# A change to a kernel

A Trainium2 kernel in raw Bass. Each change is traced through the code before it is run; then its result is given, and at the end why.

## The inputs

From the reference program:

~~~python
D_MODEL = 1024
BATCH = 1
SEQ = 256
DEPTH = 2
N_A = DEPTH // 2
N_B = DEPTH - N_A
N_META = 16
POOL_WINDOWS = (2, 4, 8, 16)
N_POOL_GROUPS = len(POOL_WINDOWS)
POOL_GROUP_DIM = D_MODEL // N_POOL_GROUPS
MAX_WINDOW = max(POOL_WINDOWS)
N_HEADS = 8
QK_NOPE_DIM = 128
QK_ROPE_DIM = 64
V_HEAD_DIM = 128
Q_LORA_RANK = 384
KV_LORA_RANK = 256
ROPE_THETA = 10000.0
ATTN_SCALE = (QK_NOPE_DIM + QK_ROPE_DIM) ** -0.5
Q_BLOCK = 128
N_EXPERT_GROUPS = 4
EXPERTS_PER_GROUP = 8
N_EXPERTS = N_EXPERT_GROUPS * EXPERTS_PER_GROUP
TOP_K_IN_GROUP = 2
D_EXPERT = 256
MOE_GROUP_ROWS = 256
RMS_EPS = 1e-6
NEG_INF = -1e30
D_FF = 2816
NORM_EPS = 1e-6
NSA_HEADS = 8
NSA_KV_HEADS = 2
NSA_GROUP = NSA_HEADS // NSA_KV_HEADS
NSA_HEAD_DIM = 64
CMP_BLOCK = 32
CMP_STRIDE = 16
SEL_BLOCK = 64
SEL_TOPK = 16
WINDOW = 512
FORCE_SCORE = 1e4
SSD_HEADS = 16
SSD_HEAD_DIM = 64
SSD_D_INNER = SSD_HEADS * SSD_HEAD_DIM
SSD_GROUPS = 2
SSD_STATE = 128
SSD_CONV = 4
SSD_CHUNK = 128
SSD_NORM_EPS = 1e-5
def setup_inputs(seed=0):
    out = dict(first_inputs(seed))
    for name, value in second_inputs(seed + 1).items():
        if name != "x":
            out[name + "_2"] = value
    return out
def setup_inputs(seed=0):
    import zlib
    import numpy as np
    out = dict(_drawn_inputs(seed))
    spreads = {}
    factors = {'b_q_norm': 3.362,
     'router_g_bias': 3.202,
     'a_cmp_pe_k_2': 191.128,
     'a_cmp_pe_v_2': 8.0,
     'c_w1_2': 8.0,
     'c_w2_2': 8.0,
     'c_ln_b_2': 5.739,
     'c_k_k_2': 7.438}
    for name, (base, spread) in spreads.items():
        noise = np.random.default_rng([zlib.crc32(name.encode()), seed]).standard_normal(out[name].shape)
        drawn = base * np.exp(spread * noise) if base else spread * noise
        out[name] = __import__('jax').numpy.asarray(drawn.astype(out[name].dtype))
    for name, factor in factors.items():
        out[name] = (out[name] * factor).astype(out[name].dtype)
    return out
~~~

## The kernel

This version passes the check below. Parts that the changes do not touch are left out, as marked.

~~~python
import math
from contextlib import ExitStack
import numpy as np
import concourse.bass as bass
from concourse import mybir
F32 = mybir.dt.float32
F32R = mybir.dt.float32r
ALU = mybir.AluOpType
ACT = mybir.ActivationFunctionType
AX = mybir.AxisListType.X
P = 128
D = 1024
KT = D // P
SEQ = 256
N_META = 16
L1 = SEQ + N_META
Q_TILES_1 = [(0, 128), (128, 128), (256, 16)]
NEG = -1e30
EPS = [1e-6, 1e-5, 64e-5, 4e-6]
# ... lines 20 to 30 left out
N_EXP = N_GROUPS * PER_GROUP
TURNS = N_EXP // 4
D_EXP = 256
# ... lines 34 to 38 left out
HD = 64
CMP_BLOCK = 32
# ... lines 41 to 58 left out
C_ID, C_ONE, C_CAUSAL, C_TRI, C_ROT, C_HEAD = 0, 128, 256, 384, 512, 640
# ... lines 60 to 112 left out
UNIT = 2048
# ... lines 114 to 147 left out
    gu = np.concatenate([g, u], axis=2)
# ... lines 149 to 153 left out
    gu = np.concatenate([g, u], axis=4)
    dn = np.asarray(down).reshape(TURNS, 4, D_EXP // P, P, 2, 512).transpose(0, 4, 2, 3, 1, 5)
# ... lines 156 to 164 left out
    first = [np.concatenate([i[f"a_cmp_w1_{kind}_2"][0].reshape(CMP_BLOCK, HD, HD).transpose(1, 0, 2).reshape(HD, -1)] * 2) for kind in "kv"]
# ... lines 166 to 226 left out
    for layer in range(2):
# ... lines 228 to 251 left out
        self.sem = nc.alloc_semaphore(name)
# ... lines 253 to 256 left out
    def at(self, n):
        return self.sem, self.base + n
    def one(self):
        self.given += 1
        return self.sem, 1
# ... lines 262 to 271 left out
        self.units, at = [], {}
# ... lines 273 to 286 left out
        self.slot, self.before, self.turn = [], [], []
# ... lines 288 to 302 left out
    def free(self, u, at):
        self.freed_by[u] = at
    def arrived(self, u):
        return self.loaded[self.slot[u]], 16 * self.turn[u]
    def buf(self, u):
        _, _, rows, n = self.units[u]
        if self.slot[u] < SLOTS:
            return self.W[0:rows, self.slot[u], 0:n]
        if self.slot[u] < SLOTS + EXTRA:
            return self.extra[0:rows, self.slot[u] - SLOTS, 0:n]
        return self.borrowed[self.slot[u] - SLOTS - EXTRA][0][0:rows, 0:n]
# ... lines 314 to 335 left out
        self.sq = nc.alloc_sbuf_tensor("sq", [P, KT, L1], F32)
        self.rs = nc.alloc_sbuf_tensor("rs", [P, 2, L1], F32)
# ... lines 338 to 340 left out
        self.ps = nc.alloc_psum_tensor("ps", [P, 8, 512], F32)
        self.small = nc.alloc_sbuf_tensor("small", [P, 8], F32)
        self.eps = nc.alloc_sbuf_tensor("eps", [P, len(EPS)], F32)
        self.dve_step, self.act_step = Signal(nc, "dve_step"), Signal(nc, "act_step")
    def sig(self, name):
        if name not in self.signals:
            self.signals[name] = self.spare.pop() if self.spare else Signal(self.nc, name)
        return self.signals[name].begin()
# ... lines 349 to 356 left out
    def con(self, at, n=P):
        return self.cst[:, at:at + n]
    def col(self, name, i=0, n=1):
        at = VEC_AT[name] + i
        return self.vec[:, at:at + n]
def link(eng, signal, instruction):
    instruction.then_inc(*signal.one())
    eng.wait_ge(*signal.now())
# ... lines 365 to 367 left out
        self.name, self.x, self.store, self.T, self.token_tiles, self.by, self.after, self.onto = name, x, store, T, tiles, by, after, onto
# ... lines 369 to 377 left out
        self.K, self.group = K, group
        self.loads = [(g, b) for g in group for b in range(len(g.loads))]
    def run(self, before, banks=8):
        K, nc, S = self.K, self.K.nc, self.K.stream
        made = K.sig("lin_made")
        stored = {"vector": K.sig("lin_stored_v"), "scalar": K.sig("lin_stored_s")}
        units = [S.take(g.name, b) for g, b in self.loads]
# ... lines 385 to 447 left out
def pool_mixer(K):
    nc, I, S = K.nc, K.ins, K.stream
    gt = KT // POOL_G
    band_unit, w_unit = S.take("pool_band"), S.take("pool_w")
    with ExitStack() as ctx:
# ... lines 453 to 465 left out
        eps_set, squared_a, squared_v, rooted, inverse = (K.sig(n) for n in ("eps_set", "squared", "squared_v", "rooted", "inverse"))
        scaled, mixed, stored_a, stored_v, made = (K.sig(n) for n in ("scaled", "mixed", "tile_stored_a", "tile_stored", "tile_made"))
# ... lines 468 to 513 left out
        def _(act):
            eps = K.eps[:, EPS.index(1e-6):EPS.index(1e-6) + 1]
# ... lines 516 to 553 left out
            def add(g):
                for m in range(g * gt, (g + 1) * gt):
                    dve.wait_ge(*made.at(m + 1))
                    nc.vector.scalar_tensor_tensor(out=K.h[:, m], in0=K.ps[:, m, 0:L1], scalar=K.col("a_scale", m),
                                                   in1=K.h[:, m], op0=ALU.mult, op1=ALU.add)
# ... lines 559 to 567 left out
def first_of(dve, K, mask, score, top):
    nc, n = K.nc, mask.shape[2]
    iota = K.con(C_IOTA + 8 - n, n).rearrange("p (a n) -> p a n", a=1).to_broadcast([P, 3, n])
    link(dve, K.dve_step, nc.vector.tensor_tensor(score, mask, iota, ALU.mult))
# ... lines 572 to 577 stand in the diff
        def sb(name, shape, dt=F32):
            return ctx.enter_context(nc.sbuf_tensor(f"{name}_{layer}", shape, dt))
        gate, pos = sb("gate", [P, 3, N_EXP]), sb("pos", [P, 3, N_EXP])
        count = sb("count", [1, 1], mybir.dt.int32)
        xh, xl, xr = sb("xh", [P, 2, D], F32R), sb("xl", [P, 2, D], F32R), sb("xr", [REST, D], F32R)
        small = sb("small", [P, 3, 64])
        S.extra = sb("w_extra", [P, EXTRA, UNIT])
        counted, placed, priced = K.sig("counted"), K.sig("pos_ready"), K.sig("gates_ready")
        x_taken, xl_made = K.sig("x_taken"), K.sig("xl_made")
        routing = route(K, layer, ctx, gain, small, gate, pos, count, (xh, xl, xr), counted, placed, priced, x_taken, xl_made)
        flat = lambda buf: buf[:].rearrange("p k t -> p (k t)")
        S.borrowed = [(flat(K.sq), routing["squares_read"])]
        gu_done, dn_done = K.sig("experts_gu_done"), K.sig("experts_dn_done")
        gu, dn = {}, {}
        for what, j in MOE_ORDER:
            u = S.take(f"moe_{what}_{layer}", j)
            if what == "gu":
                gu[j] = u
                S.free(u, gu_done.at(j + 1))
            else:
# ... lines 598 to 604 stand in the diff
            S.advance(sp)
        @block.tensor
        def _(pe):
# ... lines 608 to 614 stand in the diff
                in_slots["tensor"](pe)
        @block.scalar
        def _(act):
# ... lines 618 to 624 stand in the diff
                in_slots["scalar"](act)
        @block.vector
# ... lines 627 to 636 left out
        S.extra, S.borrowed = None, []
def route(K, layer, ctx, gain, small, gate, pos, count, x, counted, placed, priced, x_taken, xl_made):
    nc, S_ = K.nc, K.stream
    nr = N_GROUPS + N_EXP
    xh, xl, xr = x
# ... lines 642 to 645 left out
    bias = S_.buf(unit)[:, KT * 64:]
# ... lines 647 to 649 left out
    scaled, squared, summed, rooted = K.sig("scaled"), K.sig("squared"), K.sig("summed"), K.sig("rooted")
# ... lines 651 to 707 left out
        eps = EPS.index(1e-6)
# ... lines 709 to 723 left out
    def vector(dve, build_first):
# ... lines 725 to 727 left out
        S = lambda a, b: small[:, :, a:b]
# ... lines 729 to 765 left out
        def low(half):
# ... lines 767 to 790 left out
        do(v.tensor_tensor(S(24, 32), S(48, 56), S(62, 63).to_broadcast([P, 3, 8]), ALU.mult))
        do(v.tensor_tensor(S(32, 40), S(32, 40), S(24, 32), ALU.add))
        v.tensor_tensor(groups(gate[:]), in_group(32), of_group, ALU.mult).then_inc(*priced.one())
        dve.wait_ge(*priced.now())
    return {"tensor": tensor, "scalar": scalar, "vector": vector, "squares_read": summed.at(1)}
def experts_in_slots(K, layer, ctx, gate, pos, x, placed, x_taken, xl_made, gu, dn, gu_done, dn_done):
    nc, S = K.nc, K.stream
    ET = D_EXP // P
    xh, xl, xr = x
    def sb(name, shape, dt=F32):
        return ctx.enter_context(nc.sbuf_tensor(f"{name}_{layer}", shape, dt))
    sel, selr = sb("sel", [P, 2, 2, P], F32R), sb("sel_rest", [REST, 2, P], F32R)
    of_quad, gate_of = sb("slot_gates", [P, 4]), sb("slot_gate", [P, 2, 1])
    xg = sb("xg", [P, 2, KT, P])
    spread = sb("spread", [P, 2, L1], F32R)
    sil, hid = sb("slot_sil", [P, 2, D_EXP]), sb("slot_hid", [P, 2, D_EXP])
    hidT = sb("slot_hidT", [P, 2, ET, P])
    yt = sb("slot_y", [P, 2, D], F32R)
    s = lambda name: Signal(nc, f"slot_{name}_{layer}")
    sel_made, gate_ready, x_made, xg_a, xg_v = s("sel"), s("gated"), s("x_made"), s("xg_a"), s("xg_v")
    spread_made, spread_taken = s("spread"), s("spread_out")
# ... lines 812 to 839 stand in the diff
            for t, (t0, tn) in enumerate(Q_TILES_1):
                mm = nc.tensor.matmul(K.ps[:, 3, 288:292], onehot[t], gate[0:tn, t, 4 * i:4 * i + 4], start=t == 0, stop=t == 2)
            mm.then_inc(spread_made.sem, 1)
        def gate_up(i, ks):
            for k in ks:
                pe.wait_ge(*S.arrived(gu[KT * i + k]))
                w = S.buf(gu[KT * i + k])
                for j in range(4):
                    R = slice(j * CAP, (j + 1) * CAP)
                    mm = nc.tensor.matmul(K.ps[R, i % 2, :], xg[:, i % 2, k, R], w[:, j * 512:(j + 1) * 512],
                                          start=k == 0, stop=k == KT - 1, tile_position=(0, j * CAP))
# ... lines 851 to 857 stand in the diff
        def down(i):
# ... lines 859 to 872 left out
        def by_token(i, ms):
            pe.wait_ge(y_split.sem, 2 * i + 1 + ms[0] // 4)
            pe.wait_ge(spread_taken.sem, i + 1)
            for m in ms:
                if KT * i + m >= 2:
                    pe.wait_ge(added.sem, KT * i + m - 1)
# ... lines 879 to 923 stand in the diff
                nc.scalar.activation(sil[:, (i - 1) % 2], K.ps[:, (i - 1) % 2, 0:D_EXP], ACT.Silu).then_inc(silu_made.sem, 1)
                for half in range(2):
                    act.wait_ge(*dn_done.at(4 * i - 2 + 2 * half))
                    if i >= 2:
                        act.wait_ge(back.sem, KT * (i - 2) + 4 * half + 4)
# ... lines 929 to 940 stand in the diff
        column = lambda ap, tn: ap.rearrange("p (e a) -> p e a", a=1).to_broadcast([tn, 4, CAP])
        def choose(i):
            if i >= 2:
                dve.wait_ge(spread_made.sem, i - 1)
# ... lines 945 to 950 left out
            last.then_inc(sel_made.sem, 1)
        def price(i):
            dve.wait_ge(spread_taken.sem, i + 1)
            v.tensor_tensor(of_quad[:], of_quad[:], K.con(C_QUAD, 4), ALU.mult).then_inc(gate_ready.sem, 1)
            dve.wait_ge(gate_ready.sem, 2 * i + 1)
# ... lines 956 to 962 stand in the diff
            dve.wait_ge(y_taken.sem, 2 * i + 1 + half)
            v.tensor_tensor(yt[:, 1, at], K.ps[:, 4 + half], yt[:, 0, at], ALU.subtract).then_inc(y_split.sem, 1)
        if first:
# ... lines 966 to 972 stand in the diff
                dve.wait_ge(silu_made.sem, i)
                v.scalar_tensor_tensor(out=hid[:, (i - 1) % 2], in0=sil[:, (i - 1) % 2], scalar=gate_of[:, (i - 1) % 2],
                                       in1=K.ps[:, (i - 1) % 2, D_EXP:2 * D_EXP], op0=ALU.mult, op1=ALU.mult).then_inc(hid_made.sem, 1)
                dve.wait_ge(hid_turned.sem, i)
                v.tensor_copy(hidT[:, (i - 1) % 2], K.ps[:, 2, 0:ET * P].rearrange("p (m c) -> p m c", m=ET)).then_inc(hidT_made.sem, 1)
# ... lines 978 to 981 left out
            if i:
# ... lines 983 to 985 left out
                for m in range(KT):
                    if (i, m) == (TURNS, 4):
# ... lines 988 to 997 stand in the diff
        return ctx.enter_context(nc.sbuf_tensor(f"{name}_{layer}", shape, F32))
# ... lines 999 to 1001 left out
    hid, sil = [tiles[ET * j:ET * (j + 1)] for j in range(4)], tiles[4 * ET:5 * ET]
# ... lines 1003 to 1005 left out
    silu_made, gated = sg("silu_made"), sg("gated")
    gate_up_ready = lambda i, j: (gu_made.sem, 3 * i + j + 1) if j < 3 else gu_done.at(KT * (i + 1))
# ... lines 1008 to 1014 stand in the diff
            mm = nc.tensor.transpose(K.ps[0:N_EXP, 7, t0:t0 + tn], gate[0:tn, i], K.cst[0:tn, C_ID:C_ID + tn])
        mm.then_inc(turned.sem, 1)
        pe.wait_ge(copied.sem, 1)
        def gate_up(i, j):
# ... lines 1019 to 1034 left out
        for n, (i, half, j, m) in enumerate(downs):
# ... lines 1036 to 1041 left out
            for k in range(ET):
# ... lines 1043 to 1046 left out
                if n % 16 == 15:
                    mm.then_inc(dn_done.sem, 1)
            if n % 16 < 15:
                mm.then_inc(d_made.sem, 1)
    def scalar(act):
        for e in range(N_EXP):
            act.wait_ge(*gate_up_ready(*divmod(e, 4)))
# ... lines 1054 to 1060 stand in the diff
            last = nc.vector.tensor_tensor(K.xn[:, k], K.xn[:, k], K.ps[:, 6, 0:L1], ALU.mult)
        last.then_inc(copied.sem, 1)
        def hidden(e):
            dve.wait_ge(gate_spread.sem, e + 1)
            dve.wait_ge(*gate_up_ready(*divmod(e, 4)))
            for m in range(ET):
                dve.wait_ge(silu_made.sem, ET * e + m + 1)
                nc.vector.tensor_tensor(sil[m], sil[m], K.ps[:, 7, 0:L1], ALU.mult).then_inc(gated.sem, 1)
                dve.wait_ge(gated.sem, ET * e + m + 1)
                nc.vector.tensor_tensor(hid[e % 4][m], sil[m], K.ps[:, 2 + m, 0:L1], ALU.mult).then_inc(hid_made.sem, 1)
        for n, (i, half, j, m) in enumerate(downs):
# ... lines 1072 to 1106 left out
def project_heads(K, oT):
    nc, S = K.nc, K.stream
    parts, half_unit, n = 3, UNIT // 2, KT // 2
    with ExitStack() as ctx:
# ... lines 1111 to 1114 left out
        units = [S.take("b_w_o", u) for u in range(n)]
        x_high, x_split, w_high, w_split, made = K.sig("x_high"), K.sig("x_split"), K.sig("w_high"), K.sig("w_split"), K.sig("lin_made")
# ... lines 1117 to 1154 left out
            def remainder(u, j):
                dve.wait_ge(*w_high.at(2 * u + j + 1))
                nc.vector.tensor_tensor(wl[:, u % parts, halves[j]], S.buf(units[u])[:, halves[j]], wh[:, u % parts, halves[j]],
                                        ALU.subtract).then_inc(*w_split.one())
# ... lines 1159 to 1179 left out
    nc, S = K.nc, K.stream
    units = [("head", h) for h in range(4)] + [("tail", 0)] + [("head", h) for h in range(4, 8)] + [("tail", 1)]
# ... lines 1182 to 1197 left out
        rs = K.rs[:, 1]
# ... lines 1199 to 1201 left out
        hk_made, hq_made, sq_made, summed, rooted = K.sig("hk_made"), K.sig("hq_made"), K.sig("squared"), K.sig("summed"), K.sig("rooted")
# ... lines 1203 to 1227 left out
            def down(unit_pair, m, x, bank):
                u, at, wide = unit_pair[m // 2], m % 2 * P, (256, P)[m // 2]
                pe.wait_ge(*S.arrived(u))
                for k in range(KT):
                    if x is hk and m == 0:
                        pe.wait_ge(*hk_made.at(k + 1))
                    mm = nc.tensor.matmul(K.ps[:, bank, 0:L1], S.buf(u)[:, k * wide + at:k * wide + at + P], x[:, k], start=k == 0, stop=k == KT - 1)
                return mm
# ... lines 1236 to 1478 left out
    def __init__(self, K, gain, factor, rows_at=4):
        self.K, self.gain, self.grow, self.rows_at = K, gain, factor ** -2, rows_at
        K.posts += 1
        sig = lambda name: K.sig(f"post_{name}_{K.posts % 2}")
# ... lines 1483 to 1492 left out
        nc, K = self.K.nc, self.K
# ... lines 1494 to 1499 left out
    def scalar(self, act):
        nc, K = self.K.nc, self.K
        eps = EPS.index(self.grow * 1e-6)
        for t in range(2):
            act.wait_ge(*self.made.at(t + 1))
            link(act, K.act_step, nc.scalar.activation(self.junk[:, t].rearrange("p (b n) -> p b n", b=2), self.bank(t), ACT.Square, accum_out=self.ss[:, 0, t:t + 1]))
            nc.scalar.activation(self.ss[:, 1, t:t + 1], self.ss[:, 0, t:t + 1], ACT.Sqrt, bias=K.eps[:, eps:eps + 1],
                                 scale=self.grow / D).then_inc(*self.squared.one())
            act.wait_ge(*self.inverse.at(t + 1))
            nc.scalar.activation(self.y[:, t, 512:], self.bank(t)[:, 1], ACT.Copy, scale=self.ss[:, 2, t:t + 1]).then_inc(*self.scaled_a.one())
    def vector(self, dve):
        nc, K = self.K.nc, self.K
        for t in range(2):
            dve.wait_ge(*self.squared.at(t + 1))
            nc.vector.reciprocal(self.ss[:, 2, t:t + 1], self.ss[:, 1, t:t + 1]).then_inc(*self.inverse.one())
            dve.wait_ge(*self.inverse.at(t + 1))
            nc.vector.tensor_scalar(self.y[:, t, 0:512], self.bank(t)[:, 0], self.ss[:, 2, t:t + 1], None, ALU.mult).then_inc(*self.scaled_v.one())
    def update(self, dve, k):
        nc, K = self.K.nc, self.K
# ... lines 1519 to 1523 left out
        self.K, self.post, self.free_at = K, post, post.rows_at
# ... lines 1525 to 1528 left out
    def tensor(self, pe):
        self.post.turn(pe, 1)
    def scalar(self, act):
        pass
# ... lines 1533 to 1538 left out
    def vector(self, dve, k):
        self.post.update(dve, k)
class AfterExperts:
    def __init__(self, K):
        self.K, self.free_at = K, 0
        self.squared_a, self.squared_v, self.summed = K.sig("norm_squared"), K.sig("norm_squared_v"), K.sig("norm_summed")
        self.rooted, self.inverse, self.made = K.sig("norm_rooted"), K.sig("norm_inverse"), K.sig("x_made")
# ... lines 1546 to 1550 left out
    def tensor(self, pe):
        K, nc = self.K, self.K.nc
        for k in range(KT):
            pe.wait_ge(*(self.squared_a, self.squared_v)[k % 2].at(k // 2 + 1))
            mm = nc.tensor.matmul(K.ps[:, 7, 0:L1], K.con(C_ONE), K.sq[:, k], start=k == 0, stop=k == KT - 1)
        mm.then_inc(*self.summed.one())
    def scalar(self, act):
        K, nc = self.K, self.K.nc
        for k in range(0, KT, 2):
            nc.scalar.activation(K.sq[:, k], K.h[:, k], ACT.Square).then_inc(*self.squared_a.one())
        act.wait_ge(*self.summed.at(1))
        nc.scalar.activation(K.rs[:, 0], K.ps[:, 7, 0:L1], ACT.Sqrt, bias=K.eps[:, 0:1], scale=1.0 / D).then_inc(*self.rooted.one())
    def gpsimd(self, pool):
        K, nc = self.K, self.K.nc
# ... lines 1565 to 1570 left out
        K, nc = self.K, self.K.nc
# ... lines 1572 to 1575 left out
    def vector(self, dve, k):
        K, nc = self.K, self.K.nc
        nc.vector.scalar_tensor_tensor(out=K.xn[:, k, 0:SEQ], in0=K.h[:, k, N_META:], scalar=K.col("final_norm", k), in1=K.rs[:, 1, N_META:],
                                       op0=ALU.mult, op1=ALU.mult).then_inc(*self.made.one())
class NormAfterPost:
    def __init__(self, K, post, gain, X):
        self.K, self.post, self.gain, self.X = K, post, gain, X
        self.squared, self.summed, self.rooted = K.sig("norm_squared"), K.sig("norm_summed"), K.sig("norm_rooted")
        self.inverse, self.made = K.sig("norm_inverse"), K.sig("x_made")
    def total(self):
        return self.K.ps[:, self.post.rows_at, 0:SEQ]
    def tensor(self, pe):
        K, nc = self.K, self.K.nc
        self.post.turn(pe, 1)
        for k in range(KT):
            pe.wait_ge(*self.squared.at(k + 1))
            mm = nc.tensor.matmul(self.total(), K.con(C_ONE), self.X[:, k], start=k == 0, stop=k == KT - 1)
        mm.then_inc(*self.summed.one())
    def scalar(self, act):
        K, nc = self.K, self.K.nc
        for k in range(KT):
            act.wait_ge(*self.post.updated.at(k + 1))
            nc.scalar.activation(self.X[:, k], K.h[:, k, 0:SEQ], ACT.Square).then_inc(*self.squared.one())
        act.wait_ge(*self.summed.at(1))
        nc.scalar.activation(K.rs[:, 0, 0:SEQ], self.total(), ACT.Sqrt, bias=K.eps[:, 0:1], scale=1.0 / D).then_inc(*self.rooted.one())
    def root(self, dve):
        K, nc = self.K, self.K.nc
# ... lines 1603 to 1608 left out
        K, nc = self.K, self.K.nc
        nc.vector.scalar_tensor_tensor(out=self.X[:, k], in0=K.h[:, k, 0:SEQ], scalar=self.gain[:, k:k + 1], in1=K.rs[:, 1, 0:SEQ],
                                       op0=ALU.mult, op1=ALU.mult).then_inc(*self.made.one())
    def vector(self, dve):
        self.root(dve)
        for k in range(KT):
            self.make(dve, k)
def ffn(K, name, g_in, g_out, entry):
    nc, S = K.nc, K.stream
    n_down = FF_T // 2
    parts = 4
    half_unit = UNIT // 2
    gate_at, down_at = entry.free_at, 4 - entry.free_at
    with ExitStack() as ctx:
        def sb(label, shape, dt=F32):
            return ctx.enter_context(nc.sbuf_tensor(f"{label}_{K.next()}", shape, dt))
        high, low = sb("ffn_wh", [P, parts, UNIT], F32R), sb("ffn_wl", [P, parts, UNIT], F32R)
# ... lines 1626 to 1628 left out
        part_low, z = sb("ffn_part_low", [P, 2, SEQ]), sb("ffn_z", [P, 2, 2, SEQ])
        sil, hid = sb("ffn_sil", [P, 2, SEQ]), sb("ffn_hid", [P, 2, SEQ])
        sq = K.sq[:, :, 0:SEQ]
# ... lines 1632 to 1647 stand in the diff
        @block.sync
        def _(sp):
            S.advance(sp)
        @block.tensor
        def _(pe):
            tile = lambda a, k: slice((a * KT + k) * P, (a * KT + k + 1) * P)
            def by_high(b, s, a, k):
                return nc.tensor.matmul(pair_of(b)[:, a], high[:, s, tile(a, k)], X[:, k], start=k == 0, stop=False)
# ... lines 1656 to 1681 stand in the diff
                    first, final = u == 0 and k == 0, u == n_down - 1 and k == 1
                    tok = slice(t * P, (t + 1) * P)
                    for half in range(2):
                        w = slice(k * D + half * 512, k * D + (half + 1) * 512)
                        out = K.ps[:, down_at + 2 * t + half, :]
                        nc.tensor.matmul(out, hidh[:, f, tok], high[:, s, w], start=first, stop=False)
                        nc.tensor.matmul(out, hidh[:, f, tok], low[:, s, w], start=False, stop=False)
# ... lines 1689 to 1702 stand in the diff
                if n < last - 1:
                    for t in range(2):
                        mm = down(i, n % parts, t)
                    mm.then_inc(*unit_done.one())
                    continue
# ... lines 1708 to 1714 stand in the diff
            post.turn(pe, 0)
        @block.scalar
        def _(act):
            def round_unit(n, part=None):
                act.wait_ge(*S.arrived(units[n]))
                if n >= parts:
                    act.wait_ge(*unit_done.at(n - parts + 1))
                at = slice(0, UNIT) if part is None else slice(part * half_unit, (part + 1) * half_unit)
                nc.scalar.copy(high[:, n % parts, at], S.buf(units[n])[:, at]).then_inc(*w_high.one())
# ... lines 1724 to 1731 left out
                    round_unit(k // 3, (1, 0, 1)[k // 2])
            for j in range(2):
# ... lines 1734 to 1762 stand in the diff
                    pool.wait_ge(*summed.at(j))
                nc.gpsimd.tensor_tensor(sq[:, 0:w], sq[:, 0:w], sq[:, w:2 * w], ALU.add).then_inc(*summed.one())
            entry.gpsimd(pool)
        @block.vector
        def _(dve):
            def split_tokens(k):
                dve.wait_ge(*x_high.at(k + 1))
# ... lines 1770 to 1784 stand in the diff
                if b >= 8:
                    dve.wait_ge(*unit_done.at(order["dn", (b - 8) // 2] + 1))
                dve.wait_ge(*silu_made.at(b + 1))
                nc.vector.tensor_tensor(hid[:, b % 2], sil[:, b % 2], z[:, b % 2, 1], ALU.mult).then_inc(*product.one())
                dve.wait_ge(*product.at(b + 1))
                nc.vector.tensor_copy(hidh[:, b % 8], hid[:, b % 2]).then_inc(*hid_high.one())
                dve.wait_ge(*hid_high.at(b + 1))
                nc.vector.tensor_tensor(hidl[:, b % 8], hid[:, b % 2], hidh[:, b % 8], ALU.subtract).then_inc(*hid_made.one())
                dve.wait_ge(*hid_made.at(b + 1))
            entry.vector_first(dve)
            entry.vector(dve, 0)
            for k in range(KT):
# ... lines 1797 to 1808 stand in the diff
            post.vector(dve)
    return post
TT = [(0, P), (P, P)]
def nsa_ssd(K, post, gain, post_gain):
# ... lines 1813 to 1816 left out
    with ExitStack() as outer:
        joined = outer.enter_context(nc.sbuf_tensor("joined", [P, 2, 512 + SSD_INNER], F32))
        with ExitStack() as ctx:
# ... lines 1820 to 1825 left out
            with ExitStack() as inner:
                qkv = inner.enter_context(nc.sbuf_tensor("qkv", [P, 8, SEQ], F32))
                xbc = inner.enter_context(nc.sbuf_tensor("xbc", [P, XBC // P, SEQ], F32))
# ... lines 1829 to 1842 left out
def branches(K, X, qkv, tv, xbc, z, cv, rows, dta, acs, joined):
    nc, S = K.nc, K.stream
    scale = HD ** -0.5
    NT = XBC // P
# ... lines 1847 to 1850 left out
    half = CMP_STRIDE
    units = [(b, v, g) for b in range(2) for v in range(NSA_KV) for g in range(NSA_GROUP)]
# ... lines 1853 to 1870 left out
        misc, first = S.take("cmp_misc"), [S.take("cmp_w1", j) for j in range(2)]
# ... lines 1872 to 2160 left out
    nc, S = K.nc, K.stream
# ... lines 2162 to 2168 left out
        w_high, w_split, row_done = K.sig("w_high"), K.sig("w_split"), K.sig("unit_done")
        units = [S.take(name, u) for u in range(n // 2)]
# ... lines 2171 to 2185 left out
            def add(f, t, half):
                out, tok, w = K.ps[:, 4 + 2 * t + half, :], slice(t * P, (t + 1) * P), slice(half * 512, (half + 1) * 512)
                s = f % parts
                nc.tensor.matmul(out, fh[:, f, tok], wh[:, s, w], start=f == 0, stop=False)
                nc.tensor.matmul(out, fl[:, f, tok], wh[:, s, w], start=False, stop=False)
                return nc.tensor.matmul(out, fh[:, f, tok], wl[:, s, w], start=False, stop=f == n - 1)
# ... lines 2192 to 2225 left out
            def remainder(f):
                dve.wait_ge(*w_high.at(f + 1))
                nc.vector.tensor_tensor(wl[:, f % parts], rows(f), wh[:, f % parts], ALU.subtract).then_inc(*w_split.one())
# ... lines 2229 to 2244 left out
    units = [(c, g, q) for c in range(2) for g in range(SSD_GROUPS) for q in range(2)]
# ... lines 2246 to 2261 left out
        xd_made, gated, rooted = K.sig("x_ready"), K.sig("gated"), K.sig("rooted")
# ... lines 2263 to 2465 left out
def rwkv_factors(K, norm, r, k, sg, a, kk, ar, cl, low, mix_v, mix_r):
    nc, S = K.nc, K.stream
# ... lines 2468 to 2472 left out
    with ExitStack() as ctx:
        inv = ctx.enter_context(nc.sbuf_tensor("rw_inv", [P, 2, 2 * KT], F32))
        mixed = ctx.enter_context(nc.sbuf_tensor("rw_mix", [P, 3, KT, SEQ], F32))
# ... lines 2476 to 2478 left out
        raised, summed, rooted = K.sig("squared"), K.sig("summed"), K.sig("rooted")
        edge, shifted = K.sig("edge"), K.sig("shifted")
        inv_in, spread, cum, cexp = K.sig("inv_in"), K.sig("tile_made"), K.sig("exp_asked"), K.sig("exp_done")
        first, second = S.take("c_wa1"), S.take("c_wa2")
# ... lines 2483 to 2670 left out
    nc, S = K.nc, K.stream
# ... lines 2672 to 2810 left out
        S, Sd = (room2[:, j * KT * HD:(j + 1) * KT * HD].rearrange("p (f i) -> p f i", i=HD) for j in range(2))
# ... lines 2812 to 2891 left out
    nc, S = K.nc, K.stream
# ... lines 2893 to 2897 left out
        sq_in, sq_done, scaled = K.sig("exp_asked"), K.sig("exp_done"), K.sig("gated")
# ... lines 2899 to 2964 left out
    for layer in range(2):
# ... lines 2966 to 2972 left out
    K = Core(nc, ins)
# ... lines 2974 to 3000 left out
~~~

## The check

Each version is built for the chip and then run in the instruction-level simulator with its race detector on. The run must end, and the outputs must be finite and agree with the reference within bounds. A version can fail by a data race, a semaphore race, a deadlock, NaN or inf, wrong values, a read of memory that it has not written, or a refusal by the build. The simulator fills memory that was never written with NaN and refuses most reads of bytes that still belong to an earlier tile.

## Change 1, to the kernel above

~~~diff
--- before.py
+++ after.py
@@ -572,6 +572,7 @@
     link(dve, K.dve_step, nc.vector.reduce_max(top, score, AX))
     link(dve, K.dve_step, nc.vector.tensor_tensor(mask, score, top.to_broadcast([P, 3, n]), ALU.is_equal))
 REST = 32 + N_META
+QUARTER_BANKS = (2, 6, 3, 7)
 def moe(K, layer, gain):
     nc, S = K.nc, K.stream
     with ExitStack() as ctx:
@@ -598,7 +599,7 @@
                 dn[j] = u
                 S.free(u, dn_done.at(j + 1))
         in_slots = experts_in_slots(K, layer, ctx, gate, pos, (xh, xl, xr), placed, x_taken, xl_made, gu, dn, gu_done, dn_done)
-        over_all = experts_over_all(K, layer, ctx, small, in_slots["room"], in_slots["first_taken"], gate, priced, gu, dn, gu_done, dn_done)
+        over_all = experts_over_all(K, layer, ctx, small, in_slots["room"], gate, priced, gu, dn, gu_done, dn_done)
         block = ctx.enter_context(nc.Block())
         @block.sync
         def _(sp):
@@ -608,7 +609,6 @@
             routing["tensor"](pe)
             pe.wait_ge(*counted.at(1))
             fullest = K.fullest(pe, count)
-            in_slots["tensor_first"](pe)
             with pe.If(fullest > CAP):
                 over_all["tensor"](pe)
             with pe.Else():
@@ -618,7 +618,6 @@
             routing["scalar"](act)
             act.wait_ge(*counted.at(1))
             fullest = K.fullest(act, count)
-            in_slots["scalar_first"](act)
             with act.If(fullest > CAP):
                 over_all["scalar"](act)
             with act.Else():
@@ -812,28 +811,37 @@
     y_split = s("y_split")
     silu_made, hid_made, hid_turned, hidT_made = s("silu"), s("hid"), s("turn"), s("hidT")
     y_taken, back, added = s("y_out"), s("back"), s("added")
-    def tensor(pe, first=False):
+    def tensor(pe):
         def gather(i, halves):
             pe.wait_ge(sel_made.sem, i + 1)
             for half in halves:
-                if i == 0:
-                    pe.wait_ge(*x_taken.at(half + 1))
-                    pe.wait_ge(*xl_made.at(half + 1))
                 if half == 0 and i >= 2:
                     pe.wait_ge(hidT_made.sem, i - 1)
-                if half == 1 and i >= 1:
-                    pe.wait_ge(xg_v.sem, i)
                 if half == 1 and i >= 2:
-                    pe.wait_ge(spread_taken.sem, i - 1)
+                    pe.wait_ge(xg_v.sem, i - 1)
+                if half == 1:
+                    pe.wait_ge(spread_taken.sem, i)
                 for k in range(4):
-                    f, to = (4 * half + k) * P, K.ps[:, 2 + half, k * P:(k + 1) * P]
-                    for t in range(2):
-                        nc.tensor.matmul(to, xh[:, t, f:f + P], sel[:, i % 2, t], start=t == 0, stop=False)
-                        nc.tensor.matmul(to, xl[:, t, f:f + P], sel[:, i % 2, t], start=False, stop=False)
-                    mm = nc.tensor.matmul(to, xr[:, f:f + P], selr[:, i % 2], start=False, stop=True)
+                    mm = gather_slice(i, 4 * half + k, K.ps[:, 2 + half, k * P:(k + 1) * P])
                 mm.then_inc(x_made.sem, 1)
+        def gather_slice(i, k, to):
+            f = k * P
+            for t in range(2):
+                nc.tensor.matmul(to, xh[:, t, f:f + P], sel[:, i % 2, t], start=t == 0, stop=False)
+                nc.tensor.matmul(to, xl[:, t, f:f + P], sel[:, i % 2, t], start=False, stop=False)
+            return nc.tensor.matmul(to, xr[:, f:f + P], selr[:, i % 2], start=False, stop=True)
+        def gather_first(q):
+            pe.wait_ge(sel_made.sem, 1)
+            pe.wait_ge(*x_taken.at(q // 2 + 1))
+            pe.wait_ge(*xl_made.at(q // 2 + 1))
+            for k in range(2):
+                mm = gather_slice(0, 2 * q + k, K.ps[:, QUARTER_BANKS[q], k * P:(k + 1) * P])
+            mm.then_inc(x_made.sem, 1)
         def turn_gates(i):
-            pe.wait_ge(xg_v.sem, min(i + 2, TURNS))
+            if i:
+                pe.wait_ge(xg_v.sem, min(i + 1, TURNS - 1))
+            else:
+                pe.wait_ge(xg_a.sem, 3)
             onehot = [(sel[:, i % 2, t] if t < 2 else selr[0:N_META, i % 2]).bitcast(F32) for t in range(3)]
             for t, (t0, tn) in enumerate(Q_TILES_1):
                 nc.tensor.transpose(K.ps[:, 3, t0:t0 + tn], onehot[t], K.cst[0:tn, C_ID:C_ID + tn])
@@ -851,7 +859,7 @@
                 mm.then_inc(gu_done.sem, 1)
         def turn_hidden(i):
             pe.wait_ge(hid_made.sem, i + 1)
-            pe.wait_ge(xg_a.sem, min(i + 2, TURNS))
+            pe.wait_ge(xg_a.sem, 4 + min(i + 1, TURNS - 1))
             for m in range(ET):
                 mm = nc.tensor.transpose(K.ps[:, 2, m * P:(m + 1) * P], hid[:, i % 2, m * P:(m + 1) * P], K.con(C_ID))
             mm.then_inc(hid_turned.sem, 1)
@@ -879,45 +887,55 @@
                 to, f = K.ps[:, 6 + m % 2, 0:L1], slice(m * P, (m + 1) * P)
                 nc.tensor.matmul(to, yt[:, 0, f], spread[:, i % 2], start=True, stop=False)
                 nc.tensor.matmul(to, yt[:, 1, f], spread[:, i % 2], start=False, stop=True).then_inc(back.sem, 1)
-        if first:
-            gather(0, (0,))
-            return
-        for i in range(TURNS):
-            pe.wait_ge(xg_a.sem, i + 1)
-            if i:
-                pe.wait_ge(xg_v.sem, i + 1)
+        gather_first(0)
+        for q in range(4):
+            if q < 3:
+                gather_first(q + 1)
+            else:
+                turn_gates(0)
+            pe.wait_ge(xg_a.sem, q + 1)
+            gate_up(0, (2 * q, 2 * q + 1))
+        gather(1, (0, 1))
+        turn_hidden(0)
+        for i in range(1, TURNS):
+            pe.wait_ge(xg_a.sem, 4 + i)
+            pe.wait_ge(xg_v.sem, i)
             gate_up(i, (0, 1))
-            if i:
+            if i > 1:
                 turn_hidden(i - 1)
             gate_up(i, (2, 3))
-            if i:
-                down(i - 1)
-            else:
-                gather(0, (1,))
-            if i + 1 < TURNS:
-                gather(i + 1, (0,))
-            if i == 0:
-                pe.wait_ge(xg_v.sem, 1)
+            down(i - 1)
+            if i == TURNS - 1:
+                turn_gates(i)
+                by_token(i - 1, range(0, 4))
+                by_token(i - 1, range(4, KT))
+                gate_up(i, (4, 5, 6, 7))
+                continue
+            gather(i + 1, (0,))
             gate_up(i, (4, 5))
-            if i + 1 < TURNS:
-                gather(i + 1, (1,))
+            gather(i + 1, (1,))
             gate_up(i, (6,))
             turn_gates(i)
-            if i:
-                by_token(i - 1, range(0, 4))
+            by_token(i - 1, range(0, 4))
             gate_up(i, (7,))
-            if i:
-                by_token(i - 1, range(4, KT))
+            by_token(i - 1, range(4, KT))
         turn_hidden(TURNS - 1)
         down(TURNS - 1)
         by_token(TURNS - 1, range(4, KT))
-    def scalar(act, first=False):
+    def scalar(act):
         def take_x(i):
-            act.wait_ge(x_made.sem, 2 * i + 1)
+            act.wait_ge(x_made.sem, 2 * i + 3)
             nc.scalar.copy(xg[:, i % 2, 0:4], K.ps[:, 2].rearrange("p (k s) -> p k s", k=4)).then_inc(xg_a.sem, 1)
-        if first:
-            take_x(0)
-            return
+        def take_spread(i):
+            act.wait_ge(spread_made.sem, i + 1)
+            if i >= 2:
+                act.wait_ge(gate_ready.sem, 2 * i)
+            nc.scalar.copy(of_quad[:], K.ps[:, 3, 288:292])
+            nc.scalar.copy(spread[:, i % 2], K.ps[:, 3, 0:L1]).then_inc(spread_taken.sem, 1)
+        for q in range(4):
+            act.wait_ge(x_made.sem, q + 1)
+            nc.scalar.copy(xg[:, 0, 2 * q:2 * q + 2], K.ps[:, QUARTER_BANKS[q], 0:2 * P].rearrange("p (k s) -> p k s", k=2)).then_inc(xg_a.sem, 1)
+        take_spread(0)
         for i in range(TURNS + 1):
             if i:
                 act.wait_ge(*gu_done.at(KT * i))
@@ -929,12 +947,8 @@
                     nc.scalar.copy(yt[:, 0, half * 512:(half + 1) * 512], K.ps[:, 4 + half]).then_inc(y_taken.sem, 1)
             if i + 1 < TURNS:
                 take_x(i + 1)
-            if i < TURNS:
-                act.wait_ge(spread_made.sem, i + 1)
-                if i >= 2:
-                    act.wait_ge(gate_ready.sem, 2 * i)
-                nc.scalar.copy(of_quad[:], K.ps[:, 3, 288:292])
-                nc.scalar.copy(spread[:, i % 2], K.ps[:, 3, 0:L1]).then_inc(spread_taken.sem, 1)
+            if 0 < i < TURNS:
+                take_spread(i)
     def vector(dve, first=0):
         v = nc.vector
         slots = lambda ap: ap.rearrange("p (e c) -> p e c", c=CAP)
@@ -956,7 +970,7 @@
             v.reduce_sum(gate_of[:, i % 2], of_quad[:], AX).then_inc(gate_ready.sem, 1)
             dve.wait_ge(gate_ready.sem, 2 * i + 2)
         def take_x(i):
-            dve.wait_ge(x_made.sem, 2 * i + 2)
+            dve.wait_ge(x_made.sem, 2 * i + 4)
             v.tensor_copy(xg[:, i % 2, 4:8], K.ps[:, 3].rearrange("p (k s) -> p k s", k=4)).then_inc(xg_v.sem, 1)
         def split_y(i, half):
             at = slice(half * 512, (half + 1) * 512)
@@ -966,7 +980,6 @@
             choose(0)
             return
         choose(1)
-        take_x(0)
         for i in range(TURNS + 1):
             if i:
                 price(i - 1)
@@ -988,10 +1001,9 @@
                         split_y(i - 1, 1)
                     dve.wait_ge(back.sem, KT * (i - 1) + m + 1)
                     v.tensor_tensor(K.h[:, m], K.h[:, m], K.ps[:, 6 + m % 2, 0:L1], ALU.add).then_inc(added.sem, 1)
-    return {"tensor": tensor, "scalar": scalar, "vector": vector, "tensor_first": lambda pe: tensor(pe, True),
-            "scalar_first": lambda act: scalar(act, True), "vector_first": lambda dve, i: vector(dve, 1),
-            "room": (xg, sil, hid, hidT), "first_taken": xg_a}
-def experts_over_all(K, layer, ctx, small, room, first_taken, gate, priced, gu, dn, gu_done, dn_done):
+    return {"tensor": tensor, "scalar": scalar, "vector": vector, "vector_first": lambda dve, i: vector(dve, 1),
+            "room": (xg, sil, hid, hidT)}
+def experts_over_all(K, layer, ctx, small, room, gate, priced, gu, dn, gu_done, dn_done):
     nc, S = K.nc, K.stream
     ET = D_EXP // P
     def sb(name, shape):
@@ -1008,7 +1020,6 @@
     downs = [(i, half, j, m) for i in range(TURNS) for half in range(2) for j in range(4) for m in range(4)]
     def tensor(pe):
         pe.wait_ge(*priced.at(1))
-        pe.wait_ge(first_taken.sem, 1)
         for i, (t0, tn) in enumerate(Q_TILES_1):
             nc.tensor.matmul(K.ps[:, 6, t0:t0 + tn], small[0:tn, i, 21:22].to_broadcast([tn, P]), K.cst[0:tn, C_ID:C_ID + tn], start=True, stop=True)
         for i, (t0, tn) in enumerate(Q_TILES_1):
@@ -1054,7 +1065,6 @@
             for m in range(ET):
                 nc.scalar.activation(sil[m], K.ps[:, m, 0:L1], ACT.Silu).then_inc(silu_made.sem, 1)
     def vector(dve):
-        dve.wait_ge(first_taken.sem, 1)
         dve.wait_ge(turned.sem, 1)
         nc.vector.tensor_copy(gT[:], K.ps[0:N_EXP, 7, 0:L1])
         for k in range(KT):
@@ -1632,16 +1642,15 @@
         rs = K.rs[:, 1, 0:SEQ]
         x_high, x_split, squared, summed = K.sig("x_high"), K.sig("x_split"), K.sig("squared"), K.sig("squares_added")
         totalled, rooted = K.sig("summed"), K.sig("rooted")
-        w_high, w_split, first_split, unit_done = K.sig("w_high"), K.sig("w_split"), K.sig("first_split"), K.sig("unit_done")
+        w_high, w_split, unit_done = K.sig("w_high"), K.sig("w_split"), K.sig("unit_done")
         low_copied, added, scaled, silu_made, product, hid_high, hid_made = (
             K.sig(s) for s in ("low_copied", "halves_added", "pair_scaled", "silu_made", "product", "hid_high", "hid_made"))
         post = PostNorm(K, g_out, 0.5, down_at)
         order = {what: n for n, what in enumerate(FF_ORDER)}
         last = len(FF_ORDER) - 1
         units = [S.take(f"{name}_{what}", i) for what, i in FF_ORDER]
-        S.free(units[0], first_split.at(2))
-        for n, u in enumerate(units[1:], 1):
-            S.free(u, w_split.at(n))
+        for n, u in enumerate(units):
+            S.free(u, w_split.at(n + 1))
         pair_of = lambda b: K.ps[:, gate_at + 2 * (b % 2):gate_at + 2 * (b % 2) + 2]
         total = K.ps[:, down_at + 3, 0:SEQ]
         block = ctx.enter_context(nc.Block())
@@ -1656,26 +1665,31 @@
             def by_low(b, s, a, k):
                 return nc.tensor.matmul(pair_of(b)[:, a, 0:SEQ], low[:, s, tile(a, k)], XH[:, k], start=False, stop=k == KT - 1)
             def gate_up_first():
-                for k0 in range(0, KT, 4):
+                for b in range(2):
+                    for k0 in range(0, KT, 4):
+                        for a in range(2):
+                            pe.wait_ge(*w_high.at(2 * b + a + 1))
+                            for k in range(k0, k0 + 4):
+                                if b == 0:
+                                    pe.wait_ge(*x_split.at(k + 1))
+                                by_high(b, b, a, k)
+                for b in range(2):
+                    pe.wait_ge(*w_split.at(b + 1))
                     for a in range(2):
-                        pe.wait_ge(*w_high.at(a + 1))
-                        for k in range(k0, k0 + 4):
-                            pe.wait_ge(*x_split.at(k + 1))
-                            by_high(0, 0, a, k)
-                for a in range(2):
-                    pe.wait_ge(*first_split.at(a + 1))
-                    for k in range(KT):
-                        mm = by_low(0, 0, a, k)
-                return mm
+                        for k in range(KT):
+                            mm = by_low(b, b, a, k)
+                    mm.then_inc(*unit_done.one())
             def gate_up(b, n):
-                if b >= 2:
-                    pe.wait_ge(*added.at(b - 1))
-                pe.wait_ge(*w_split.at(n))
+                pe.wait_ge(*added.at(b - 1))
+                pe.wait_ge(*w_split.at(n + 1))
                 for a in range(2):
                     for k in range(KT):
                         by_high(b, n % parts, a, k)
                         mm = by_low(b, n % parts, a, k)
-                return mm
+                    if n == 2 and a == 0:
+                        pe.wait_ge(*summed.at(3))
+                        nc.tensor.matmul(total, K.con(C_ONE), sq[:, 0], start=True, stop=True).then_inc(*totalled.one())
+                mm.then_inc(*unit_done.one())
             def down(u, s, t):
                 for k in range(2):
                     f = (2 * u + k) % 8
@@ -1689,14 +1703,14 @@
                         mm = nc.tensor.matmul(out, hidl[:, f, tok], high[:, s, w], start=False, stop=final)
                 return mm
             entry.tensor(pe)
+            gate_up_first()
             for n, (what, i) in enumerate(FF_ORDER[0:last]):
+                if n < 2:
+                    continue
                 if what == "gu":
-                    (gate_up(i, n) if n else gate_up_first()).then_inc(*unit_done.one())
-                    if n == 1:
-                        pe.wait_ge(*summed.at(3))
-                        nc.tensor.matmul(total, K.con(C_ONE), sq[:, 0], start=True, stop=True).then_inc(*totalled.one())
+                    gate_up(i, n)
                     continue
-                pe.wait_ge(*w_split.at(n))
+                pe.wait_ge(*w_split.at(n + 1))
                 pe.wait_ge(*hid_made.at(2 * i + 2))
                 if i == 0:
                     pe.wait_ge(*rooted.at(1))
@@ -1708,7 +1722,7 @@
                 for t in range(2):
                     down(i, n % parts, t)
                     if t == 0:
-                        pe.wait_ge(*w_split.at(last))
+                        pe.wait_ge(*w_split.at(last + 1))
                         pe.wait_ge(*hid_made.at(2 * i + 4))
                     down(i + 1, last % parts, t).then_inc(*post.made.one())
             pe.wait_ge(*added.at(FF_T))
@@ -1734,29 +1748,36 @@
                 for k in range(4 * j, 4 * j + 4):
                     last_square = nc.scalar.activation(sq[:, k], entry.src(k), ACT.Square)
                 last_square.then_inc(*squared.one())
+            def copy_low(b):
+                act.wait_ge(*unit_done.at(order["gu", b] + 1))
+                if b:
+                    act.wait_ge(*added.at(b))
+                nc.scalar.copy(part_low[:], pair_of(b)[:, :, SEQ:]).then_inc(*low_copied.one())
+            def silu(b):
+                act.wait_ge(*scaled.at(b + 1))
+                nc.scalar.activation(sil[:, b % 2], z[:, b % 2, 0], ACT.Silu).then_inc(*silu_made.one())
             round_unit(2)
+            copy_low(0)
+            round_unit(3)
+            copy_low(1)
+            round_unit(4)
+            act.wait_ge(*totalled.at(1))
+            nc.scalar.activation(K.rs[:, 0, 0:SEQ], total, ACT.Sqrt, bias=K.eps[:, 0:1], scale=1.0 / D).then_inc(*rooted.one())
+            silu(0)
+            silu(1)
             for n, (what, i) in enumerate(FF_ORDER):
+                if n < 2:
+                    continue
                 if what == "gu":
-                    act.wait_ge(*unit_done.at(n + 1))
-                    if i:
-                        act.wait_ge(*added.at(i))
-                    nc.scalar.copy(part_low[:], pair_of(i)[:, :, SEQ:]).then_inc(*low_copied.one())
+                    copy_low(i)
                 if n + 3 <= last:
                     round_unit(n + 3)
                 if what == "gu":
-                    if i == 0:
-                        act.wait_ge(*totalled.at(1))
-                        nc.scalar.activation(K.rs[:, 0, 0:SEQ], total, ACT.Sqrt, bias=K.eps[:, 0:1], scale=1.0 / D).then_inc(*rooted.one())
-                    act.wait_ge(*scaled.at(i + 1))
-                    nc.scalar.activation(sil[:, i % 2], z[:, i % 2, 0], ACT.Silu).then_inc(*silu_made.one())
+                    silu(i)
             entry.settled(act)
             post.scalar(act)
         @block.gpsimd
         def _(pool):
-            for part in range(2):
-                pool.wait_ge(*w_high.at(part + 1))
-                at = slice(part * half_unit, (part + 1) * half_unit)
-                nc.gpsimd.tensor_tensor(low[:, 0, at], S.buf(units[0])[:, at], high[:, 0, at], ALU.subtract).then_inc(*first_split.one())
             pool.wait_ge(*squared.at(2))
             for j, w in enumerate((4, 2, 1)):
                 if j:
@@ -1770,15 +1791,13 @@
                 nc.vector.scalar_tensor_tensor(out=XL[:, k], in0=entry.src(k), scalar=g_in[:, k:k + 1], in1=XH[:, k],
                                                op0=ALU.mult, op1=ALU.subtract).then_inc(*x_split.one())
             def remainder(n):
-                dve.wait_ge(*w_high.at(n + 3))
+                dve.wait_ge(*w_high.at(n + 3 if n else 2))
                 s = n % parts
                 nc.vector.tensor_tensor(low[:, s], S.buf(units[n]), high[:, s], ALU.subtract).then_inc(*w_split.one())
-            def scale(b):
+            def add(b):
                 dve.wait_ge(*low_copied.at(b + 1))
                 nc.vector.tensor_tensor(z[:, b % 2], pair_of(b)[:, :, 0:SEQ], part_low[:], ALU.add).then_inc(*added.one())
-                if b == 0:
-                    dve.wait_ge(*rooted.at(1))
-                    link(dve, K.dve_step, nc.vector.reciprocal(rs, K.rs[:, 0, 0:SEQ]))
+            def scale(b):
                 dve.wait_ge(*added.at(b + 1))
                 nc.vector.tensor_tensor(z[:, b % 2], z[:, b % 2], K.rs[:, 1:2, 0:SEQ].to_broadcast([P, 2, SEQ]), ALU.mult).then_inc(*scaled.one())
             def times(b):
@@ -1797,12 +1816,26 @@
                 if k + 1 < KT:
                     entry.vector(dve, k + 1)
                 split_tokens(k)
+            remainder(0)
             remainder(1)
             remainder(2)
+            add(0)
+            remainder(3)
+            add(1)
+            dve.wait_ge(*rooted.at(1))
+            link(dve, K.dve_step, nc.vector.reciprocal(rs, K.rs[:, 0, 0:SEQ]))
+            scale(0)
+            scale(1)
+            remainder(4)
+            times(0)
+            times(1)
             for n, (what, i) in enumerate(FF_ORDER):
+                if n < 2:
+                    continue
                 if what == "gu":
+                    add(i)
                     scale(i)
-                if 1 <= n <= last - 2:
+                if 3 <= n <= last - 2:
                     remainder(n + 2)
                 if what == "gu":
                     times(i)
~~~

### Trace

1. The diff in order.
- `QUARTER_BANKS = (2, 6, 3, 7)` is new. `first_taken`, `tensor_first` and `scalar_first` leave `moe` and `experts_over_all`.
- `gather` gets new waits on `xg_v` and `spread_taken`. `gather_slice` and `gather_first` (banks 2, 6, 3, 7) are new. `turn_gates` (bank 3) and `turn_hidden` (bank 2) get new `xg_v` and `xg_a` thresholds.
- The PE turn loop is rewritten: turn 0 runs in quarters, and turns 1 to 7 follow.
- ScalarE: four quarter copies, `take_spread(0)` up front, `take_x` at `2 * i + 3`. VectorE: `take_x` at `2 * i + 4`, and no `take_x(0)`.
- `ffn`: `first_split` goes, all remainders move to VectorE, `w_split` shifts by one, units 0 and 1 run together, and `add` is split from `scale`.

2. Counts of `x_made`. `gather_first` adds 1 for each q, giving 4. `gather(1)` gives 5 and 6, and `gather(i)` gives 2i+3 and 2i+4. ScalarE `take_x(1)` waits for 5 and VectorE `take_x(1)` for 6; for i = 7 they are 17 and 18, which matches. `xg_a` reaches 4 after the quarters and 4+i after `take_x(i)`; `xg_v` reaches i. The PE's `pe.wait_ge(xg_a.sem, 4 + i)` and `pe.wait_ge(xg_v.sem, i)` therefore fit.

3. Quarter banks. Does `turn_gates(0)` overwrite bank 3 while quarter 2 is still being read? Its wait `pe.wait_ge(xg_a.sem, 3)` is met when the third ScalarE copy, that of bank 3, completes. Quarter 0 leaves bank 2 at `xg_a` = 1, and PE has waited for 4 before `gather(1, (0, 1))`. This closes for banks 2 and 3. Banks 6 and 7 are next written by `by_token(0, ...)`, long after `xg_a` = 4.

4. Who gives `spread_taken`? Only `take_spread(i)`, once for each turn:
`act.wait_ge(spread_made.sem, i + 1)` ... `.then_inc(spread_taken.sem, 1)`.
`spread_made` is given only by `turn_gates`, once for each turn, on its last matmul. So `spread_taken` >= n needs `turn_gates(n - 1)` to have completed on PE. The waits `pe.wait_ge(spread_taken.sem, i + 1)` in `by_token` and the same threshold in `price` agree with one count per turn.

5. The first use of the new wait in `gather`:
`if half == 1: pe.wait_ge(spread_taken.sem, i)`.
PE's order at the start is `gather_first(0)`, then for q = 0 to 3 the next quarter or `turn_gates(0)`, `gate_up(0, ...)`, then `gather(1, (0, 1))`. For `gather(1)` half 1 the threshold is 1. `turn_gates(0)` was issued at q = 3, so `spread_made` becomes 1, ScalarE runs `take_spread(0)` after its quarter copies, and `spread_taken` becomes 1. The wait is met.

6. Next trip, loop i = 1. PE issues `gate_up(1, (0, 1))`, `gate_up(1, (2, 3))`, `down(0)`, `gather(2, (0,))`, `gate_up(1, (4, 5))`, `gather(2, (1,))`, `gate_up(1, (6,))`, and only then `turn_gates(1)`. Is the threshold of `gather(2, (1,))` reachable at its place? The argument is 2, so the waits are `xg_v` >= 1, which `take_x(1)` gives, and `spread_taken` >= 2.

7. `spread_taken` stands at 1 there. The second increment comes from `take_spread(1)` on ScalarE, reached in its loop at i = 1 under `if 0 < i < TURNS`. It begins with a wait for `spread_made` >= 2, and that increment is the last matmul of `turn_gates(1)`. This instruction stands behind the waiting `gather(2, (1,))` in PE's own stream. The Trainium skill's overview gives each engine its own instruction stream and program counter, with synchronization only through semaphores, so a blocked wait cannot be passed by a later MATMUL; the tensor engine page allows only LDWEIGHTS to be pulled ahead. PE waits on ScalarE, and ScalarE waits on PE.

8. Could another increment fill the gap? `spread_taken` is a fresh `Signal` per layer from `s("spread_out")`, and its only printed increment is in `take_spread`. The removed text asked for `i - 1`, which for `gather(2)` is 1 and was met by turn 0. The new threshold suits `gather(1)`, before which `turn_gates(0)` has run, and is one too high for every later call. The cycle does not depend on timing.

9. Does the slot branch run at all? It is the `Else` of `fullest > CAP`. CAP is 32, since `tile_position=(0, j * CAP)` packs four experts into 128 columns. With 272 tokens over 32 experts, the slot path is the intended common one, but the routing counts cannot be worked out from the printed lines. In the overflow branch, dropping `first_taken` matches the removal of the unconditional first gather, so nothing there waits on a missing increment.

10. The `ffn` counts, briefly. `w_high` is 4 after two halves each of units 0 and 1. `remainder(0)` waits for 2, `remainder(1)` for 4, `remainder(2)` for 5, so `n + 3 if n else 2` fits. `w_split` is n+1 after `remainder(n)`, and the readers wait for `n + 1`. The `total` matmul moves into `gate_up` with n == 2; whether entry 2 of `FF_ORDER` is a gate-up unit lies in left-out lines.

11. Weighing. The quarter banks and the renumbered semaphores hold. The wait of `gather(2, (1,))` for `spread_taken` >= 2 precedes the only producer on its own engine, so in the first mixture layer that takes the slot branch PE and ScalarE should stop in turn 1 on every schedule. VectorE then has no `x_made` = 8 to go on with. The forecast is a hang, with doubt only about which branch runs.

Verdict before the run: it deadlocks (chance of passing: 4 in 100).

### Result

The version failed with a data race.

~~~text
RaceCondition: Single-core race (core 0)
READ(gate_0) without proper synchronization with prior op WRITE(gate_0) which is DVE instruction #83, but this READ is only synchronized with DVE instructions through #74.
Prior Instruction I-4686 : DVE TensorTensor wait:S[dve_step]>=32 out=[dt.float32@gate_0_set:[[96, 128], [1, 96]]] in=[dt.float32@small_0_set+32:[[192, 128], [64, 3], [0, 4], [1, 8]], dt.float32@small_0_set+12:[[192, 128], [64, 3], [1, 4], [0, 8]]] op=AluOpType.mult  update:S[eps_set]++1
Current Instruction I-3219 :  PE Matmult out=[dt.float32@ps_set+1824:[[4096, 128], [1, 4]]] in=[dt.float32@gate_0_set:[[96, 128], [1, 4]], dt.float32@sel_0_set:[[512, 128], [1, 128]]] start_tensor_calc=True stop_tensor_calc=False tile_size=(128, 128) tile_position=(0, 0) 
~~~

## Trying a fix

PE's read of `gate_0` into `ps_set+1824`, which is bank 3 column 288, is the gates matmul in `turn_gates(0)`. It is not ordered after DVE #83, the final multiply in `route` that writes `gate` and gives `priced` (printed as `eps_set`, a reused semaphore). The old `xg_v` wait included `take_x(0)`, which DVE reaches after `priced`. The change's `pe.wait_ge(xg_a.sem, 3)` follows only gathers and ScalarE copies, for which DVE's early `choose(0)` suffices. PE must wait for `priced`; doing so here leaves the gathers early. Steps 6 to 8 found a second fault: `gather(2, (1,))` needs `spread_taken` 2 before `turn_gates(1)`. The last use of bank 3 by gates requires count 1 for `gather(1)` and i - 1 afterwards.

~~~diff
--- before.py
+++ after.py
@@ -599,5 +599,5 @@
                 dn[j] = u
                 S.free(u, dn_done.at(j + 1))
-        in_slots = experts_in_slots(K, layer, ctx, gate, pos, (xh, xl, xr), placed, x_taken, xl_made, gu, dn, gu_done, dn_done)
+        in_slots = experts_in_slots(K, layer, ctx, gate, pos, (xh, xl, xr), placed, priced, x_taken, xl_made, gu, dn, gu_done, dn_done)
         over_all = experts_over_all(K, layer, ctx, small, in_slots["room"], gate, priced, gu, dn, gu_done, dn_done)
         block = ctx.enter_context(nc.Block())
@@ -793,5 +793,5 @@
         dve.wait_ge(*priced.now())
     return {"tensor": tensor, "scalar": scalar, "vector": vector, "squares_read": summed.at(1)}
-def experts_in_slots(K, layer, ctx, gate, pos, x, placed, x_taken, xl_made, gu, dn, gu_done, dn_done):
+def experts_in_slots(K, layer, ctx, gate, pos, x, placed, priced, x_taken, xl_made, gu, dn, gu_done, dn_done):
     nc, S = K.nc, K.stream
     ET = D_EXP // P
@@ -821,5 +821,5 @@
                     pe.wait_ge(xg_v.sem, i - 1)
                 if half == 1:
-                    pe.wait_ge(spread_taken.sem, i)
+                    pe.wait_ge(spread_taken.sem, max(i - 1, 1))
                 for k in range(4):
                     mm = gather_slice(i, 4 * half + k, K.ps[:, 2 + half, k * P:(k + 1) * P])
@@ -843,4 +843,5 @@
             else:
                 pe.wait_ge(xg_a.sem, 3)
+                pe.wait_ge(*priced.at(1))
             onehot = [(sel[:, i % 2, t] if t < 2 else selr[0:N_META, i % 2]).bitcast(F32) for t in range(3)]
             for t, (t0, tn) in enumerate(Q_TILES_1):
~~~

`priced` is incremented by the very write that the message names, and the overflow branch already waits for the same count, so the gate read is ordered. The new `spread_taken` thresholds run 1, 1, 2 up to 6, each given by a `turn_gates` already issued, and `xg_v` guards the gathered half of bank 3. What remains is later code that the run never reached: the turn tail, and `ffn`, which hangs if entry 2 of `FF_ORDER` is no gate-up unit. Chance of passing: 83 in 100.

The patched version passed the check.

The pass, not repeated on a chip, bears out the two waits together. The `priced` wait cures the race; the run tests the `spread_taken` hunk only alongside it. `choose(0)` alone does not suffice for the gathers: `pe.wait_ge(*xl_made.at(q // 2 + 1))` and `x_taken` bind them too. That DVE reaches `take_x(0)` after `priced` rests partly on left-out lines. In the patch `gate_up(0, (6, 7))` also stands behind `priced`.

## Why change 1 failed

The deciding rule is the Trainium skill's overview: engines run independently and synchronize only through semaphores. Before the change, the second `xg_v` count came from `take_x(1)`, behind VectorE's own `dve.wait_ge(*priced.now())`, so the wait covered `gate` by transitivity; the ScalarE copy count of 3 does not. A chip would be exposed too, reading old `gate` bytes whenever VectorE lags; how often is not run.

The trace in hindsight. Step 3 examined `turn_gates(0)` and closed `pe.wait_ge(xg_a.sem, 3)` for bank 3 alone. It did not ask what else the replaced `xg_v` wait had covered, and no step asked who writes `gate`, the matmul's moving operand. The guard that `experts_over_all` keeps for its own reads, `pe.wait_ge(*priced.at(1))`, was the printed hint.

The hang of steps 6 to 8 is sound from the code, and the patched version removes it. The race comes earlier, at turn 0, so the hang was not run. Step 11 therefore named a later fault and missed the earlier one; its sentence that the renumbered semaphores hold is false for the `xg_a` wait of `turn_gates(0)`, which does not follow the write of `gate`. Step 9's doubt about the branch is settled by the reported matmul, which belongs to the slot path.

To carry over. When a change replaces a wait by one on another engine's count, list everything that the instructions behind it read and write, SBUF inputs as well as the PSUM bank. Then check that the new wait, or another that also stands before them, follows the last writer of what they read and the last users of what they write. With two faults in hand, place both in issue order before naming the first.
